# A change to a kernel

A Trainium2 kernel in raw Bass. Each change is traced through the code before it is run; then its result is given, and at the end why.

## The inputs

From the reference program:

~~~python
D_MODEL = 1024
BATCH = 1
SEQ = 512
DEPTH = 2
N_MEM = 256
HEAD_DIM = 64
N_MEM_HEADS = 4
MEM_WIDTH = N_MEM_HEADS * HEAD_DIM
CONV_WIDTH = D_MODEL - MEM_WIDTH
CONV_K = 3
N_Q_HEADS = CONV_WIDTH // HEAD_DIM
N_KV_HEADS = 4
GROUP = N_Q_HEADS // N_KV_HEADS
Q_WIDTH = N_Q_HEADS * HEAD_DIM
KV_WIDTH = N_KV_HEADS * HEAD_DIM
A_PROJ = 3 * CONV_WIDTH + MEM_WIDTH
B_PROJ = Q_WIDTH + MEM_WIDTH
WINDOW = 128
BLOCK = 128
REL_BUCKETS = 32
REL_MAX_DIST = 128
D_FF = ((8 * D_MODEL + 3 * 256 - 1) // (3 * 256)) * 256
N_A = DEPTH // 2
N_B = DEPTH - N_A
EPS = 1e-5
DEPTH_2 = 1
NSA_HEADS = 8
NSA_KV_GROUPS = 2
NSA_HEAD_DIM = 64
NSA_WIDTH = NSA_HEADS * NSA_HEAD_DIM
NSA_KV_WIDTH = NSA_KV_GROUPS * NSA_HEAD_DIM
CMP_LEN = 32
CMP_STRIDE = 16
CMP_HIDDEN = 256
SEL_BLOCK = 64
SEL_TOPN = 16
WINDOW_2 = 512
Q_BLOCK = 128
ROPE_THETA = 500000.0
ROPE_DIM = NSA_HEAD_DIM // 4
RET_HEADS = 4
RET_QK_DIM = 128
RET_V_DIM = 256
RET_QK_WIDTH = RET_HEADS * RET_QK_DIM
RET_CHUNK = 128
def setup_inputs(seed=0):
    out = dict(first_inputs(seed))
    for name, value in second_inputs(seed + 1).items():
        if name != "x":
            out[name + "_2"] = value
    return out
def setup_inputs(seed=0):
    import zlib
    import numpy as np
    out = dict(_drawn_inputs(seed))
    spreads = {}
    factors = {'kv_norm': 4.045,
     'b_sinks': 6.336,
     'mem_norm': 7.334,
     'b_nsa_gate_2': 8.0,
     'cmp_pe_k_2': 64.0,
     'cmp_pe_v_2': 8.0}
    for name, (base, spread) in spreads.items():
        noise = np.random.default_rng([zlib.crc32(name.encode()), seed]).standard_normal(out[name].shape)
        drawn = base * np.exp(spread * noise) if base else spread * noise
        out[name] = __import__('jax').numpy.asarray(drawn.astype(out[name].dtype))
    for name, factor in factors.items():
        out[name] = (out[name] * factor).astype(out[name].dtype)
    return out
~~~

## The kernel

This version passes the check below. Parts that the changes do not touch are left out, as marked.

~~~python
import math
import concourse.bass as bass
import numpy as np
from concourse import mybir
F32 = mybir.dt.float32
R32 = mybir.dt.float32r
BF16 = mybir.dt.bfloat16
ACT = mybir.ActivationFunctionType
ALU = mybir.AluOpType
AX = mybir.AxisListType
P = 128
S = 512
D = 1024
KT = D // P
NMEM = 256
HD = 64
# ... lines 17 to 19 left out
TB = S // P
# ... lines 21 to 26 left out
MASKED = -1.0e30
# ... lines 28 to 43 left out
N_SECOND = 176
N_GATE = 186
N_RET = 187
N_ZN = 203
# ... lines 48 to 53 left out
V_MIX0, V_MEM, V_FFN0, V_MIX1, V_FFN1, V_LAST, V_PRE, V_POST = range(8)
SQUARES = 9
LAST_DVE = 6
NCMP = 31
CLEN = 32
CSTRIDE = 16
GH = 4
RH = 4
RDV = 256
EMPTY = -1.0e29
TINY = float(np.finfo(np.float32).tiny)
def out_index(n):
    return n if n <= N_DOWN0 else n - 8 if n <= N_DOWN1 else n - 16
def build(nc, a, out):
    base = (nc.sbuf_base + 31) // 32 * 32
    top = [base]
    def at(name, shape, dtype, offset):
        return nc.alloc_sbuf_tensor_at(name, shape, dtype, offset=offset)
    def sb(name, shape, dtype=F32):
        size = int(np.prod(shape[1:])) * (2 if dtype == BF16 else 4)
        t = at(name, shape, dtype, top[0])
        top[0] += (size + 31) // 32 * 32
        return t
# ... lines 77 to 89 left out
    mv1 = sb("mv1", [P, 2, NMEM])
    ident = sb("ident", [P, P])
    ones = sb("ones", [P, P])
    gains = sb("gains", [P, 9, KT])
    conv_w = sb("conv_w", [P, CT, 3])
    sinks = sb("sinks", [P, 12])
    half = sb("half", [P, TB])
    acc2 = sb("acc2", [P, S])
# ... lines 98 to 113 stand in the diff
    rs = sb("rs", [P, TB])
    nmx = sb("nmx", [P, 2, TB])
    den = sb("den", [P, 2, TB])
    sq = at("sq", [P, 2, S], F32, tmp_at)
    sq2 = at("sq2", [P, 2, S], F32, tmp_at + 4096)
    g0 = top[0]
    K1 = 1024
# ... lines 121 to 156 left out
    qn = at("qn", [P, GH, S], F32, g0)
    ks = at("ks", [P, S], F32, g0 + 8 * K1)
    kw = at("kw", [P, S], F32, g0 + 10 * K1)
    windows = [at(f"windows{i}", [P, CLEN // 2, 2 * NCMP], F32, g0 + (12 + 8 * i) * K1) for i in range(2)]
    p_n = at("p_n", [P, 2, GH, S], F32, g0 + 12 * K1)
    rope_n = at("rope_n", [P, 2, S], F32, g0 + 28 * K1)
    rot_r = at("rot_r", [P, 2, S], F32, g0 + 28 * K1)
    vs = at("vs", [P, TB, P], F32, g0 + 32 * K1)
    vw = at("vw", [P, TB, P], F32, g0 + 34 * K1)
    rope_r = at("rope_r", [P, 2, S], F32, g0 + 36 * K1)
# ... lines 167 to 173 stand in the diff
    qr = at("qr", [P, RH, S], F32, g0 + 56 * K1)
    kr = at("kr", [P, RH, S], F32, g0 + 64 * K1)
    vr = at("vr", [P, TB, RH * RDV], F32, g0 + 72 * K1)
    ya_hi = at("ya_hi", [P, GH, S], R32, g0)
    ya_lo = at("ya_lo", [P, GH, S], R32, g0 + 8 * K1)
    decay = at("decay", [P, RH, S], F32, g0 + 16 * K1)
    att = at("att", [P, TB, S], F32, g0 + 24 * K1)
    on = at("on", [P, TB, RDV], F32, g0 + 32 * K1)
# ... lines 182 to 184 left out
    yb_lo = at("yb_lo", [P, KT, S], R32, g0 + 72 * K1)
    mg_hi = at("mg_hi", [P, KT, S], R32, g0)
    mg_lo = at("mg_lo", [P, KT, S], R32, g0 + 32 * K1)
# ... lines 188 to 194 stand in the diff
    raw_in = [sem(f"raw_in{i}") for i in range(RAW)]
    x_in = [sem(f"x_in{i}") for i in range(4)]
# ... lines 197 to 206 left out
    lin_read = sem("lin_read")
# ... lines 208 to 216 left out
    rstd_ready = sem("rstd_ready")
# ... lines 218 to 269 left out
    w1k_in = sem("w1k_in")
    w1v_in = sem("w1v_in")
# ... lines 272 to 275 left out
    turn_mm = sem("turn_mm")
    turn_ready = sem("turn_ready")
# ... lines 278 to 284 stand in the diff
    gate_mm = sem("gate_mm")
    gate_ready = sem("gate_ready")
    cm_scores = sem("cm_scores")
    cm_step = sem("cm_step")
    cm_exp = sem("cm_exp")
    cm_probs = sem("cm_probs")
# ... lines 291 to 302 left out
    oa_ready = sem("oa_ready")
# ... lines 304 to 325 left out
    scratch = nc.dram_tensor("rel_scratch", (12, P, NREL), F32, kind="Internal").ap()
# ... lines 327 to 337 left out
    NS = 16
    NS_FIRST, RT_FIRST = N_RET, N_ZN + 2
# ... lines 340 to 389 left out
    with nc.Block() as block:
        @block.sync
        def _(sp):
# ... lines 393 to 403 left out
            sp.dma_start(ident[:], a["ident"]).then_inc(const_in, 16)
# ... lines 405 to 425 left out
            for n in range(N_SECOND, N_GATE):
                if n == N_SECOND + RAW:
                    sp.wait_ge(lin_read, out_index(N_SECOND))
                    sp.dma_start(w1[:, 0], a["cmp_w1"][0]).then_inc(w1k_in, 16)
                if n == N_SECOND + RAW + 2:
                    sp.dma_start(w1[:, 1], a["cmp_w1"][1]).then_inc(w1v_in, 16)
# ... lines 432 to 449 left out
                sp.dma_start(out[:, k, :], x[:, k, :]).then_inc(out_done, 16)
            sp.wait_ge(out_done, 16 * KT)
# ... lines 452 to 457 stand in the diff
                pool.memset(acc[:], 0.0).then_inc(acc_ready, 1)
                pool.wait_ge(acc_ready, SQUARES * v + 1)
            def squares(v, cols=S):
                clear(v)
                for k in range(KT):
                    pool.wait_ge(sq_ready, KT * v + k + 1)
                    pool.wait_ge(acc_ready, SQUARES * v + 1 + k)
                    pool.tensor_tensor(acc[:, 0:cols], acc[:, 0:cols], sq[:, k % 2, 0:cols],
                                       ALU.add).then_inc(acc_ready, 1)
# ... lines 467 to 501 left out
            for k in range(KT):
                pool.wait_ge(sq_ready, KT * V_LAST + k + 1)
                pool.wait_ge(acc_ready, SQUARES * V_LAST + 1 + k)
                pool.tensor_tensor(acc[:], acc[:], sq[:, k % 2, :], ALU.add).then_inc(acc_ready, 1)
                pool.wait_ge(sq2_ready, k + 1)
                pool.wait_ge(acc2_ready, k + 1)
                pool.tensor_tensor(acc2[:], acc2[:], sq2[:, k % 2, :], ALU.add).then_inc(acc2_ready, 1)
            power(V_LAST)
            pool.wait_ge(norm_var, V_PRE + 1)
            pool.tensor_tensor(rs2[:], var[:], half[:], ALU.pow).then_inc(norm_pow, 1)
            for i, n in enumerate(m for t in range(N_SECOND, N_END) for m in handled(t) if m in ROPE):
                kind, dst = ROPE[n]
                pool.wait_ge(rope_in, 16 * 2)
                pool.wait_ge(lin_read, out_index(n) + 1)
# ... lines 516 to 520 left out
                pool.tensor_tensor(dst, dst, turned, ALU.add).then_inc(rope_ready, 1)
# ... lines 522 to 526 left out
            pool.wait_ge(rstd_ready, V_POST + 1)
            pool.wait_ge(x1_ready, KT)
            for k in range(LAST_DVE, KT):
                pool.tensor_tensor(yg[:, k, :], yg[:, k, :], rstd[:], ALU.mult).then_inc(fin_gain2, 1)
                pool.wait_ge(fin_gain2, k - LAST_DVE + 1)
                pool.tensor_tensor(x[:, k, :], x[:, k, :], yg[:, k, :], ALU.add).then_inc(out_part2, 1)
        @block.scalar
        def _(act):
# ... lines 535 to 556 left out
            def spread(v, dst, cols=S):
                act.wait_ge(norm_spread, v + 1)
                act.activation(dst, ps[:, stat_bank, 0:cols], ACT.Copy).then_inc(rstd_ready, 1)
            def residual(k, q, v, g, slot, first=False):
                act.wait_ge(lin_read, q + 1)
# ... lines 562 to 692 left out
            act.wait_ge(lin_read, out_index(N_QM1))
            act.wait_ge(table_out, 16)
            rows = bass.AP(tensor=scratch.tensor, offset=scratch.offset + P - 1,
                           ap=[[NREL - 1, P], [P * NREL, 12], [1, 256]])
            act.dma_start(bias[:], rows).then_inc(bias_in, 16)
# ... lines 698 to 747 left out
            act.wait_ge(lin_read, out_index(N_SECOND))
            act.dma_start(rope_n[:], a["rope"][0]).then_inc(rope_in, 16)
            act.dma_start(rope_r[:], a["rope"][1]).then_inc(rope_in, 16)
            def ns_exps(u):
                b, g, br, keys = ns_unit(u)
                act.wait_ge(ns_max, u + 1)
                if u >= 2:
                    act.wait_ge(ns_turned, GH * (u - 1))
# ... lines 756 to 759 left out
            def ns_normalise(u):
                keys = ns_unit(u)[3]
                act.wait_ge(ns_den, 2 * u + 2)
                act.wait_ge(ns_exp, GH * u + GH)
# ... lines 764 to 766 left out
            def ns_evac(u, js):
# ... lines 768 to 770 left out
                for j in js:
                    act.wait_ge(ns_turned, GH * u + j + 1)
# ... lines 773 to 775 left out
            def ns_out(u):
                b, g, br, keys = ns_unit(u)
                if g and br:
                    act.wait_ge(ns_pv, u + 1)
                    act.activation(oa[:, :, b * P:(b + 1) * P],
                                   ps[:, 1, :].rearrange("p (j t) -> p j t", j=GH), ACT.Copy)\
                        .then_inc(oa_ready, 1)
# ... lines 783 to 785 left out
            def gate_strip(n, func):
                e = gated_index(n)
                act.wait_ge(lin_read, out_index(n) + 1)
# ... lines 789 to 819 left out
            for n in range(N_SECOND, N_END):
# ... lines 821 to 833 left out
                if NS_FIRST < n <= NS_FIRST + NS:
                    ns_evac(n - 1 - NS_FIRST, (2, 3))
                if n == NS_FIRST + NS:
                    ns_out(NS - 1)
                if n == N_SECOND + 3:
# ... lines 839 to 851 stand in the diff
                    act.activation(tmp[0:24, 2, :], tmp[0:24, 2, :], ACT.Sigmoid, bias=gate_b[:])\
# ... lines 853 to 862 stand in the diff
                    act.wait_ge(ns_turned, GH * NS)
                    act.dma_start(decay[:], a["decay"]).then_inc(decay_in, 16)
# ... lines 865 to 869 left out
        def _(dve):
# ... lines 871 to 881 left out
            def variance(v, eps, tiles=TB):
                dve.wait_ge(norm_sum, v + 1)
                dve.tensor_scalar(var[:, 0:tiles], ps[:, stat_bank, 0:tiles], 1.0 / D, eps,
                                  ALU.mult, ALU.add).then_inc(norm_var, 1)
# ... lines 886 to 891 left out
            def scaled(n, bank, dst, factor=None):
# ... lines 893 to 897 left out
                ins.then_inc(lin_read, 1)
            def memory_scaled(n, bank, dst):
                dve.wait_ge(blk_done, n + 1)
                dve.tensor_tensor(dst, ps[:, bank, 0:NMEM], rmem[:], ALU.mult).then_inc(lin_read, 1)
            def residual(k, n, bank):
                dve.wait_ge(blk_done, n + 1)
                dve.tensor_tensor(x[:, k, :], x[:, k, :], ps[:, bank, :], ALU.add).then_inc(lin_read, 1)
            def mem_maxima(layer, i):
                u = 4 * layer + i
                dve.wait_ge(mem_scores, u + 1)
                dve.tensor_reduce(nmx[:, u % 2, :], ps[:, 2:4, :].rearrange("p k (b m) -> p (k b) m", b=2),
                                  AX.X, ALU.max, negate=True).then_inc(mem_max, 1)
            def mem_normalise(layer, i):
                u, pm = 4 * layer + i, (pm0, pm1)[layer]
                dve.wait_ge(mem_exp, 4 * u + 4)
                dve.reciprocal(den[:, u % 2, :], den[:, u % 2, :]).then_inc(mem_rden, 1)
# ... lines 914 to 949 left out
            def l0_epilogue(n):
                bank = bank_of(n)
# ... lines 952 to 968 left out
                elif what == 1:
                    scaled(n, bank, v_s[:])
                    dve.wait_ge(lin_read, n + 1)
                    dve.tensor_tensor(v_s[:], v_s[:], u_s[:], ALU.mult).then_inc(conv_step, 1)
# ... lines 973 to 975 left out
                    for back in (1, 2):
                        dve.wait_ge(conv_step, 5 * i + 1 + back)
                        dve.scalar_tensor_tensor(y_s[:, back:S], v_s[:, 0:S - back],
                                                 conv_w[:, i, 2 - back:3 - back], y_s[:, back:S],
                                                 ALU.mult, ALU.add).then_inc(conv_step, 1)
                else:
                    scaled(n, bank, u_s[:])
                    dve.wait_ge(lin_read, n + 1)
                    dve.tensor_tensor(y_s[:], y_s[:], u_s[:], ALU.mult).then_inc(conv_step, 1)
# ... lines 985 to 992 left out
            for n in range(N_QM0, N_OUT0 + 1):
                if n in (1, 2, 3, 4, 5, 9):
                    split(n + 1, KT * P)
                if n == 4:
                    dve.wait_ge(rstd_ready, 1)
                    for m in range(3):
                        l0_epilogue(m)
                if n == 9:
                    dve.wait_ge(rstd_ready, 2)
# ... lines 1002 to 1028 left out
            def ffn(layer, n0, v, q0):
                def body(i, first=False, last=False):
                    for j in range(2):
# ... lines 1032 to 1045 left out
                        dve.tensor_tensor(tmp[:, 2 * j + 1, :], tmp[:, 2 * j, :], tmp[:, 2 * j + 1, :],
                                          ALU.mult).then_inc(gu_ready, 1)
# ... lines 1048 to 1082 left out
            def sw_maxima(u):
# ... lines 1084 to 1098 left out
                dve.tensor_reduce(nmx[:, u % 2, 0:GROUP], s_sw[:, u % 2, :, 0:1 + keys], AX.X, ALU.max,
                                  negate=True).then_inc(sw_max, 1)
            def sw_normalise(u):
                keys = sw_unit(u)[3]
                dve.wait_ge(sw_exp, GROUP * (u + 1))
                dve.reciprocal(den[:, u % 2, 0:GROUP], den[:, u % 2, 0:GROUP]).then_inc(sw_den, 1)
                dve.wait_ge(sw_den, u + 1)
                some = GROUP - 1
                dve.tensor_tensor(p_sw[:, u % 2, 0:some, 1:1 + keys], p_sw[:, u % 2, 0:some, 1:1 + keys],
                                  den[:, u % 2, 0:some].unsqueeze(2).to_broadcast([P, some, keys]),
                                  ALU.mult).then_inc(sw_probs, 1)
# ... lines 1110 to 1134 left out
            for n in range(N_QM1, N_OUT1 + 1):
                if n == N_QM1 + 2:
                    diagonal(V_MIX1)
                    split(n + 1, KT * P)
                    dve.wait_ge(rstd_ready, V_MIX1 + 1)
# ... lines 1140 to 1162 left out
            def rotate(n):
                kind, i = ROPE[n][0], turned_before(n)[0]
                dve.wait_ge(rope_in, 16 * 2)
                if kind:
                    dve.wait_ge(lin_read, out_index(n) + 1)
# ... lines 1168 to 1171 left out
                    dve.tensor_tensor(dst[HD:P], src[0:HD], sin[0:HD], ALU.mult).then_inc(rope_sin, 1)
# ... lines 1173 to 1175 left out
                dve.tensor_tensor(strip_of(n), ps[:, turn_bank(n), :], (rope_n, rope_r)[kind][:, 1, :],
                                  ALU.mult).then_inc(rope_sin, 1)
# ... lines 1178 to 1181 left out
            def windows_of(i):
                if i == 0:
                    dve.wait_ge(rope_ready, 1)
                else:
                    dve.wait_ge(lin_read, out_index(N_SECOND + 1) + 1)
                dve.wait_ge(small2_in, 16 * 5)
                for g in range(2):
                    for odd in range(2):
                        of, to = slice(HD * g, HD * g + HD), slice(HD * odd, HD * odd + HD)
                        src = (kcr, vcr)[i][of].rearrange("p (c l o) -> p l c o", l=CSTRIDE // 2, o=2)
                        for w in range(2):
                            ls = slice(CSTRIDE // 2 * w, CSTRIDE // 2 * (w + 1))
                            place = pe2[of, i, odd, ls].unsqueeze(2).to_broadcast([HD, CSTRIDE // 2, NCMP])
# ... lines 1195 to 1223 stand in the diff
                dve.tensor_reduce(nmx[:, u % 2, :], ps[:, 2:6, 0:keys], AX.X, ALU.max, negate=True)\
                    .then_inc(ns_max, 1)
            def ns_normalise(u):
                b, g, br, keys = ns_unit(u)
                dve.wait_ge(ns_exp, GH * u + GH)
                dve.reciprocal(den[:, u % 2, :], den[:, u % 2, :]).then_inc(ns_den, 1)
                dve.wait_ge(ns_den, 2 * u + 1)
                dve.wait_ge(gate_ready, 1)
                dve.tensor_tensor(den[:, u % 2, :], den[:, u % 2, :],
                                  gate_n[:, b, 12 * g + 1 + br:12 * g + 12:3], ALU.mult).then_inc(ns_den, 1)
# ... lines 1234 to 1237 left out
            def ns_evac(u):
# ... lines 1239 to 1241 left out
                dve.wait_ge(ns_turned, GH * u + 1)
                dve.tensor_copy(pT_n[:, 0:b + 1, 0:P], ps[:, 6, 0:keys].rearrange("p (c t) -> p c t", t=P))\
                    .then_inc(ns_pTd, 1)
            def cmp_evac(u):
                if ns_unit(u)[2]:
                    dve.wait_ge(cm_turned, u // 2 + 1)
                    dve.tensor_copy(pT_c[:], ps[0:NCMP, 6, :]).then_inc(cm_pT, 1)
# ... lines 1249 to 1270 left out
            def ret_norm(h):
# ... lines 1272 to 1274 left out
                for ic in range(TB):
                    dve.tensor_scalar(on[:, ic, :], ret_bank(ic), bn2[:, h % 2, ic, 0:1],
                                      bn2[:, h % 2, ic, 1:2], ALU.subtract, ALU.mult).then_inc(rt_norm, 1)
# ... lines 1278 to 1283 left out
            def epilogue(n):
                bank, q = bank_of(n), out_index(n)
# ... lines 1286 to 1289 left out
                elif n == N_GATE:
                    dve.wait_ge(blk_done, n + 1)
                    dve.tensor_tensor(tmp[0:24, 2, :], ps[0:24, bank, :], rstd[0:24, :], ALU.mult)\
                        .then_inc(lin_read, 1)
# ... lines 1294 to 1302 left out
                elif n < N_MA or N_ZR <= n < N_MB:
                    i = n - N_ZN if n < N_MA else n - N_ZR
                    scaled(n, bank, t)
                    if n < N_MA:
                        dve.wait_ge(oa_ready, TB)
# ... lines 1308 to 1312 left out
                    dve.tensor_tensor(t, t, o, ALU.mult).then_inc(prod_ready, 1)
                    left_over(k, t, hi[:, i, :], lo[:, i, :])
                elif n < N_ZR:
# ... lines 1316 to 1318 left out
                    else:
                        dve.wait_ge(blk_done, n + 1)
                        dve.wait_ge(gated, e + 1)
                        dve.tensor_tensor(merged[:, i, :], t, ps[:, bank, :], ALU.mult).then_inc(lin_read, 1)
                elif n < N_FIN:
# ... lines 1324 to 1326 left out
                    else:
                        dve.wait_ge(blk_done, n + 1)
                        dve.wait_ge(gated, e + 1)
                        dve.tensor_tensor(t, t, ps[:, bank, :], ALU.mult).then_inc(lin_read, 1)
                        dve.wait_ge(lin_read, q + 1)
                        dve.tensor_tensor(t, t, merged[:, i, :], ALU.add).then_inc(prod_ready, 1)
                        left_over(12 + i, t, mg_hi[:, i, :], mg_lo[:, i, :])
            for n in range(N_SECOND, N_END):
                if n == N_SECOND + 3:
                    dve.wait_ge(rstd_ready, V_LAST + 1)
                    epilogue(N_SECOND)
                    epilogue(N_SECOND + 1)
                if n == N_RET + 1:
# ... lines 1340 to 1351 stand in the diff
                    ret_statistics(n - RT_FIRST - 1)
                if N_SECOND < n < N_END - 1:
                    split(n + 1, width(n + 1))
                if short(n):
# ... lines 1356 to 1361 stand in the diff
                    dve.wait_ge(norm_sum, V_PRE + 1)
                    variance(V_LAST, EPS_A)
                if n == N_SECOND + 2:
                    dve.wait_ge(norm_sum, V_PRE + 1)
                    dve.wait_ge(norm_pow, V_LAST + 1)
                    dve.tensor_tensor(rs3[:], rs[:], rs[:], ALU.mult).then_inc(pre_step, 1)
                    dve.wait_ge(pre_step, 1)
                    dve.tensor_tensor(rs3[:], rs3[:], ps[:, stat_bank, TB:2 * TB], ALU.mult)\
                        .then_inc(pre_step, 1)
                    dve.wait_ge(pre_step, 2)
                    dve.tensor_scalar(var[:], rs3[:], 1.0 / D, EPS_B, ALU.mult, ALU.add).then_inc(norm_var, 1)
                    dve.wait_ge(norm_pow, V_PRE + 1)
                    dve.tensor_tensor(rs2[:], rs2[:], rs[:], ALU.mult).then_inc(pre_step, 1)
                    dve.wait_ge(pre_step, 3)
                    diagonal(V_LAST, rs=rs2)
                if n == N_SECOND + 3:
                    dve.wait_ge(norm_spread, V_LAST + 1)
                    diagonal(V_PRE)
                for m in handled(n):
                    (rotate if m in ROPE else turn)(m)
                if N_SECOND + 4 <= n < N_SECOND + 12:
                    k = n - N_SECOND - 4
                    dve.wait_ge(rstd_ready, V_PRE + 1)
                    dve.scalar_tensor_tensor(x[:, k, :], x[:, k, :], gains[:, G_FINAL, k:k + 1], r1[:],
# ... lines 1386 to 1400 stand in the diff
                    ret_mask(n - RT_FIRST)
                if RT_FIRST + 1 <= n < RT_FIRST + 1 + RH:
# ... lines 1403 to 1407 left out
            dve.wait_ge(rstd_ready, V_POST + 1)
            dve.wait_ge(x1_ready, KT)
            for k in range(LAST_DVE):
# ... lines 1411 to 1413 left out
                dve.tensor_tensor(x[:, k, :], x[:, k, :], yg[:, k, :], ALU.add).then_inc(out_part, 1)
        @block.tensor
        def _(pe):
            def strip(n, hi, lo, bank, kt=KT, k0=0, cols=S, slot=None, start=True, stop=True,
                      ready=None, rows=P, late=None,
                      aside=None):
# ... lines 1420 to 1491 left out
            for n in range(N_QM0, N_OUT0):
# ... lines 1493 to 1500 left out
                if n == 8:
                    pe.wait_ge(rstd_ready, 1)
# ... lines 1503 to 1505 left out
                if N_MEMKV + 6 <= n <= N_MEMKV + 9:
                    t = n - N_MEMKV - 6
                    pe.wait_ge(lin_read, n - 1)
# ... lines 1509 to 1515 left out
                if n == N_CONV + 1:
                    pe.wait_ge(lin_read, N_CONV)
# ... lines 1518 to 1521 left out
                if last:
                    pe.wait_ge(lin_read, last[-1] + 1)
# ... lines 1524 to 1530 left out
            def out_phase(n0, late):
                for m in range(KT):
                    n = n0 + m
                    pe.wait_ge(lin_read, out_index(n) - (1 if m else 0))
                    strip(n, y_hi, y_lo, out_bank(n), late=None if m else late)
            def ffn(n0, v, q0, count):
                def body(i, first=False):
                    for j in range(4):
# ... lines 1539 to 1543 left out
                        if not first:
                            pe.wait_ge(lin_read, i * 4 + (q0 + j - 3))
# ... lines 1546 to 1550 left out
            def down(layer, n0, q0):
                with pe.Fori(0, KT // 2, 1) as i:
                    for j in range(2):
                        n = i * 4 + (n0 + 2 * j)
                        pe.wait_ge(lin_read, i * 2 + (q0 + j - 1))
# ... lines 1556 to 1564 left out
            def sw_scores_of(u):
# ... lines 1566 to 1572 left out
                else:
                    pe.wait_ge(mem_exp, 32)
                    pe.wait_ge(lin_read, out_index(N_Q + 2) + 1)
                if u == NSW // 2:
                    pe.wait_ge(lin_read, out_index(N_OUT1 - 1) + 1)
# ... lines 1578 to 1596 left out
            def sw_values(u):
# ... lines 1598 to 1602 left out
                elif s == 0:
                    pe.wait_ge(lin_read, out_index(N_OUT1 - (1 if u else 3)) + 1)
# ... lines 1605 to 1616 left out
            for n in range(N_QM1, N_OUT1):
# ... lines 1618 to 1621 left out
                if n in (N_KV + 4, N_KV + 5):
                    t = n - N_KV - 4
                    pe.wait_ge(lin_read, out_index(N_KV + 2 + t) + 1)
                    pe.wait_ge(vn_ready, t) if t else pe.wait_ge(rstd_ready, V_MIX1 + 1)
# ... lines 1626 to 1628 left out
                if n == N_Q - 1:
                    pe.wait_ge(lin_read, out_index(N_Q - 1))
# ... lines 1631 to 1637 left out
                if last:
                    pe.wait_ge(lin_read, out_index(last[-1]) + 1)
# ... lines 1640 to 1650 left out
            def exchange(n):
                i = turned_before(n)[0]
                pe.wait_ge(lin_read, out_index(n) + 1)
                pe.matmul(ps[:, turn_bank(n), :], perm[:, ROPE[n][0], :], strip_of(n), start=True, stop=True)\
                    .then_inc(rope_mm, 1)
            def turn(n):
                pe.wait_ge(lin_read, out_index(n) + 1)
                for b in range(TB):
                    ins = pe.transpose(ps[:, turn_bank(n), b * P:(b + 1) * P],
                                       strip_of(n)[:, b * P:(b + 1) * P], ident[:])
                ins.then_inc(turn_mm, 1)
            def bank_read(n):
                if n in ROPE:
# ... lines 1664 to 1708 stand in the diff
                if u:
                    pe.wait_ge(ns_exp, GH * u)
                for j in range(GH):
                    pe.matmul(ps[:, 2 + j, 0:keys], qn[r, j, b * P:(b + 1) * P], (ks, kw)[br][r, 0:keys],
                              start=True, stop=False)
                    ins = pe.matmul(ps[:, 2 + j, b * P:keys], ident_b, causal, start=False, stop=True)
                ins.then_inc(ns_scores, 1)
            def ns_turn(u, js):
                b, g, br, keys = ns_unit(u)
                pe.wait_ge(*((ns_probs_d, u + 1) if js[0] == 0 else (ns_probs_a, 2 * u + 2)))
                for j in js:
                    if j >= 2:
                        pe.wait_ge(*((ns_pTd, u + 1) if j == 2 else (ns_pTa, 3 * u + 1)))
                    for c in range(b + 1):
                        ins = pe.transpose(ps[:, 6 + j % 2, c * P:(c + 1) * P],
                                           p_n[:, u % 2, j, c * P:(c + 1) * P], ident[:])
                    ins.then_inc(ns_turned, 1)
# ... lines 1726 to 1741 stand in the diff
                                    start=(br == 0 and c == 0), stop=False)
                if br:
                    pe.wait_ge(cm_pT, u // 2 + 1)
                    ins = pe.matmul(o, vc[:, g, :], pT_c[:], start=False, stop=True)
# ... lines 1746 to 1787 left out
            def beside_ns(n, k):
                u = n - 1 - NS_FIRST
                if k == 0 and ns_unit(u)[2]:
                    cmp_turn(u)
                if n == NS_FIRST + NS and k == 2:
                    ns_values(NS - 1)
                if k == 2 and on_tensor(n):
                    pe.wait_ge(ns_pTa, 3 * u + 3)
                    turns(n)
            for n in range(N_SECOND, N_END):
# ... lines 1798 to 1808 left out
                if n == N_SECOND + 4:
                    pe.wait_ge(rstd_ready, V_LAST + 1)
# ... lines 1811 to 1814 left out
                if n == N_RET + 1:
                    pe.wait_ge(gate_sig, 1)
                    bank_read(N_SECOND + 9)
                    for b in range(TB):
                        ins = pe.transpose(ps[:, 6, 24 * b:24 * b + 24], tmp[0:24, 2, b * P:(b + 1) * P],
                                           ident[0:24, 0:24])
                    ins.then_inc(gate_mm, 1)
                if NS_FIRST < n <= NS_FIRST + NS:
                    u = n - 1 - NS_FIRST
# ... lines 1824 to 1830 stand in the diff
                            pe.wait_ge(cm_pT, u // 2)
                        for m in on_tensor(n - 1):
                            bank_read(m)
                        ns_turn(u, (0, 1))
                        if u < NS - 1:
                            ns_scores_of(u + 1)
# ... lines 1837 to 1851 stand in the diff
                    bank_read(N_ZN - 1)
                if RT_FIRST + 2 <= n < RT_FIRST + 2 + RH:
# ... lines 1854 to 1861 left out
                elif last:
                    pe.wait_ge(lin_read, out_index(last[-1]) + 1)
                if n == N_MA + 1:
                    pe.wait_ge(zl_ready, GH)
                if n == N_MB + 1:
                    pe.wait_ge(zl_ready, GH + KT)
                if n == N_FIN:
                    strip(n, mg_hi, mg_lo, bank_of(n), ready=(zl_ready, GH + KT))
                elif n > N_FIN:
                    strip(n, mg_hi, mg_lo, bank_of(n))
                elif N_MA <= n < N_ZR and (n - N_MA) % 2:
                    strip(n, ya_hi, ya_lo, bank_of(n), kt=GH)
                elif n >= N_MB and (n - N_MB) % 2:
                    strip(n, yb_hi, yb_lo, bank_of(n))
# ... lines 1876 to 1886 stand in the diff
def strips(w):
    k, n = w.shape
# ... lines 1889 to 1891 left out
def head_order():
    return np.concatenate([np.arange(h * HD, (h + 1) * HD) for p in zip(LOW, HIGH) for h in p])
# ... lines 1894 to 1912 left out
def rotary_tables():
# ... lines 1914 to 1918 left out
    for d in range(P):
        if d % HD < 16:
            ang = (pos * inv_n[d % 8]).astype(np.float32)
            out[0, d, 0], out[0, d, 1] = np.cos(ang), np.sin(ang) * (-1 if d % HD < 8 else 1)
# ... lines 1923 to 1925 left out
def mask_table():
    q, k = np.arange(P)[:, None], np.arange(P)[None, :]
# ... lines 1928 to 1934 stand in the diff
    diff = (np.arange(S)[None, :] - np.arange(P)[:, None]).astype(np.float32)
    out = np.exp(np.maximum(diff, 0)[:, None, :] * log_g[None, :, None]) * (diff >= 0)[:, None, :]
# ... lines 1937 to 2004 left out
~~~

## The check

Each version is built for the chip and then run in the instruction-level simulator with its race detector on. The run must end, and the outputs must be finite and agree with the reference within bounds. A version can fail by a data race, a semaphore race, a deadlock, NaN or inf, wrong values, a read of memory that it has not written, or a refusal by the build. The simulator fills memory that was never written with NaN and refuses most reads of bytes that still belong to an earlier tile. The race detector takes semaphore waits and drains, with what follows from them, as order. Queue order serves between TensorE's matmuls and transposes, except in the row-tile case below; on another engine it does not order a compute instruction's write after an earlier compute instruction's read, whatever the distance. It also counts as data races, when nothing orders them, two engines on one PSUM bank and 32-partition quadrant, reads included; two matmuls from different row tiles of one tiling mode into one bank and quadrant; and two Pool instructions in which different Q7 cores both read or both write the same 16 partitions, the cores being counted from each operand's start partition. A wait on an engine's compute instruction covers its earlier compute instructions. Most reads of SBUF or PSUM bytes last written under another tensor's name are refused, padding included.

## Change 1, to the kernel above

~~~diff
--- before.py
+++ after.py
@@ -98,16 +98,16 @@
     perm = sb("perm", [P, 2, P])
     w2 = sb("w2", [P, 2, 2, HD])
     pe2 = sb("pe2", [P, 2, 2, CLEN // 2])
-    masks = sb("masks", [P, 2 * P + TB * GH * NCMP], BF16)
+    masks = sb("masks", [P, 2 * P + TB * NCMP], BF16)
     gate_n = sb("gate_n", [P, TB, 24])
-    hid = sb("hid", [P, 2, 2 * NCMP])
-    kc = sb("kc", [P, NCMP])
+    hid = sb("hid", [P, 2, 2, 2 * NCMP])
+    kc = sb("kc", [P, 2 * NCMP])
     vc = sb("vc", [NCMP, 2, HD])
     gate_b = sb("gate_b", [24, 1])
     rs2 = sb("rs2", [P, TB])
     rs3 = sb("rs3", [P, TB])
-    nm16 = sb("nm16", [P, 16])
-    d16 = sb("d16", [P, 16])
+    nm32 = sb("nm32", [P, 32])
+    d32 = sb("d32", [P, 32])
     bn6 = sb("bn6", [P, TB, 6])
     bn2 = sb("bn2", [P, 2, TB, 2])
     var = sb("var", [P, TB])
@@ -167,7 +167,8 @@
     kcr = at("kcr", [P, S], F32, g0 + 40 * K1)
     vcr = at("vcr", [P, S], F32, g0 + 42 * K1)
     oa = at("oa", [P, GH, S], F32, g0 + 40 * K1)
-    p_c = at("p_c", [P, 2, 16, NCMP], F32, g0 + 48 * K1)
+    hidT = at("hidT", [P, 256], F32, g0 + 16 * K1)
+    p_c = at("p_c", [P, 2, GH * 2, 2, NCMP], F32, g0 + 48 * K1)
     pT_c = at("pT_c", [NCMP, GH * P], F32, g0 + 52 * K1)
     r1 = at("r1", [P, S], F32, g0 + 54 * K1)
     w1 = at("w1", [P, 2, CLEN // 2, 256], F32, g0 + 56 * K1)
@@ -188,7 +189,7 @@
     yg = at("yg", [P, KT, S], F32, g0 + 16 * K1)
     ident_b = masks[:, 0:P]
     causal = masks[:, P:2 * P]
-    mask_c = masks[:, 2 * P:]
+    mask_c = masks[:, 2 * P:].rearrange("p (b c) -> p b c", b=TB)
     ps = nc.alloc_psum_tensor("ps", [P, 8, S], F32)
     def sem(name):
         return nc.alloc_semaphore(name)
@@ -278,7 +279,10 @@
     windows_ready = sem("windows_ready")
     cmp_hidden = sem("cmp_hidden")
     cmp_gelu = sem("cmp_gelu")
+    cmp_turned = sem("cmp_turned")
+    cmp_hid = sem("cmp_hid")
     cmp_mm = sem("cmp_mm")
+    kc_clear = sem("kc_clear")
     cmp_ready = sem("cmp_ready")
     x1_ready = sem("x1_ready")
     gate_sig = sem("gate_sig")
@@ -452,6 +456,7 @@
         @block.gpsimd
         def _(pool):
             pool.memset(ones[:], 1.0).then_inc(ones_ready, 1)
+            pool.memset(kc[:], 0.0).then_inc(kc_clear, 1)
             def clear(v):
                 if v:
                     pool.wait_ge(norm_sum, v)
@@ -839,13 +844,12 @@
                     spread(V_LAST, rstd[:])
                 if n == N_SECOND + 4:
                     spread(V_PRE, r1[:])
-                if n in (N_SECOND + 6, N_SECOND + 8):
-                    i = (n - N_SECOND - 6) // 2
-                    act.wait_ge(cmp_hidden, i + 1)
-                    if i:
-                        act.wait_ge(cmp_mm, 1)
-                    act.activation(hid[:], ps[:, 7 if i else 4, 0:4 * NCMP].rearrange("p (m c) -> p m c", m=2),
-                                   ACT.Gelu_apprx_tanh).then_inc(cmp_gelu, 1)
+                if n == N_SECOND + 8:
+                    act.wait_ge(cmp_hidden, 1)
+                    for i in range(2):
+                        rows = slice(HD * i, HD * i + 2 * NCMP)
+                        act.activation(hidT[rows, :], ps[rows, 4, 0:256], ACT.Gelu_apprx_tanh)\
+                            .then_inc(cmp_gelu, 1)
                 if n == N_RET:
                     act.wait_ge(small2_in, 16 * 5)
                     act.wait_ge(lin_read, out_index(N_GATE) + 1)
@@ -853,10 +857,9 @@
                         .then_inc(gate_sig, 1)
                 if NS_FIRST <= n < NS_FIRST + NS:
                     ns_exps(n - NS_FIRST)
-                if NS_FIRST <= n < NS_FIRST + 2:
-                    g = n - NS_FIRST
-                    act.wait_ge(cm_step, 3 * g + 3)
-                    act.activation(p_c[:, g], p_c[:, g], ACT.Exp).then_inc(cm_exp, 1)
+                if n == NS_FIRST:
+                    act.wait_ge(cm_step, 3)
+                    act.activation(p_c[:], p_c[:], ACT.Exp).then_inc(cm_exp, 1)
                 if NS_FIRST < n < NS_FIRST + NS:
                     ns_normalise(n - NS_FIRST)
                 if n == RT_FIRST - 1:
@@ -1195,29 +1198,32 @@
                             dve.tensor_tensor(windows[i][to, ls, g * NCMP:(g + 1) * NCMP],
                                               src[:, :, w:w + NCMP, odd], place, ALU.add)\
                                 .then_inc(windows_ready, 1)
-            def cmp_maxima(g):
-                s = ps[:, 7, 0:16 * NCMP].rearrange("p (k c) -> p k c", c=NCMP)
-                dve.wait_ge(cm_scores, g + 1)
-                dve.tensor_reduce(nm16[:], s, AX.X, ALU.max, negate=True).then_inc(cm_step, 1)
-                dve.wait_ge(cm_step, 3 * g + 1)
-                dve.tensor_scalar(nm16[:], nm16[:], -EMPTY, None, ALU.min).then_inc(cm_step, 1)
-                dve.wait_ge(cm_step, 3 * g + 2)
-                dve.tensor_tensor(p_c[:, g], s, nm16[:].unsqueeze(2).to_broadcast([P, 16, NCMP]), ALU.add)\
-                    .then_inc(cm_step, 1)
-            def cmp_normalise(g):
-                dve.wait_ge(cm_exp, g + 1)
-                dve.tensor_reduce(d16[:], p_c[:, g], AX.X, ALU.add).then_inc(cm_probs, 1)
-                dve.wait_ge(cm_probs, 5 * g + 1)
-                dve.tensor_scalar(d16[:], d16[:], TINY, None, ALU.max).then_inc(cm_probs, 1)
-                dve.wait_ge(cm_probs, 5 * g + 2)
-                dve.reciprocal(d16[:], d16[:]).then_inc(cm_probs, 1)
-                dve.wait_ge(cm_probs, 5 * g + 3)
+            def cmp_maxima():
+                s = ps[:, 1:8:6, 0:16 * NCMP].rearrange("p h (k c) -> p h k c", c=NCMP)
+                nm = nm32[:].rearrange("p (h k) -> p h k", h=2)
+                dve.wait_ge(cm_scores, 1)
+                dve.tensor_reduce(nm, s, AX.X, ALU.max, negate=True).then_inc(cm_step, 1)
+                dve.wait_ge(cm_step, 1)
+                dve.tensor_scalar(nm32[:], nm32[:], -EMPTY, None, ALU.min).then_inc(cm_step, 1)
+                dve.wait_ge(cm_step, 2)
+                dve.tensor_tensor(p_c[:].rearrange("p h k g c -> p h (k g) c"), s,
+                                  nm.unsqueeze(3).to_broadcast([P, 2, 16, NCMP]), ALU.add).then_inc(cm_step, 1)
+            def cmp_normalise():
+                p = p_c[:].rearrange("p h k g c -> p (h k g) c")
+                dve.wait_ge(cm_exp, 1)
+                dve.tensor_reduce(d32[:], p, AX.X, ALU.add).then_inc(cm_probs, 1)
+                dve.wait_ge(cm_probs, 1)
+                dve.tensor_scalar(d32[:], d32[:], TINY, None, ALU.max).then_inc(cm_probs, 1)
+                dve.wait_ge(cm_probs, 2)
+                dve.reciprocal(d32[:], d32[:]).then_inc(cm_probs, 1)
+                dve.wait_ge(cm_probs, 3)
                 dve.wait_ge(gate_ready, 1)
-                w = d16[:].rearrange("p (b j) -> p b j", b=TB)
-                dve.tensor_tensor(w, w, gate_n[:, :, 12 * g:12 * g + 12:3], ALU.mult).then_inc(cm_probs, 1)
-                dve.wait_ge(cm_probs, 5 * g + 4)
-                dve.tensor_tensor(p_c[:, g], p_c[:, g], d16[:].unsqueeze(2).to_broadcast([P, 16, NCMP]),
-                                  ALU.mult).then_inc(cm_probs, 1)
+                w = d32[:].rearrange("p (b j g) -> p b j g", b=TB, j=GH)
+                gates = gate_n[:].rearrange("p b (g j r) -> p b j g r", g=2, j=GH)[:, :, :, :, 0]
+                dve.tensor_tensor(w, w, gates, ALU.mult).then_inc(cm_probs, 1)
+                dve.wait_ge(cm_probs, 4)
+                dve.tensor_tensor(p, p, d32[:].unsqueeze(2).to_broadcast([P, 32, NCMP]), ALU.mult)\
+                    .then_inc(cm_probs, 1)
             def ns_maxima(u):
                 keys = ns_unit(u)[3]
                 dve.wait_ge(ns_scores, u + 1)
@@ -1340,12 +1346,9 @@
                     dve.wait_ge(gate_mm, 1)
                     dve.tensor_copy(gate_n[:], ps[:, 6, 0:24 * TB].rearrange("p (b c) -> p b c", b=TB))\
                         .then_inc(gate_ready, 1)
-                    cmp_maxima(1)
                     ns_normalise(0)
                 if n >= N_SECOND + 3 and not short(n):
                     epilogue(n - 1)
-                if n == N_RET:
-                    cmp_maxima(0)
                 if NS_FIRST < n <= NS_FIRST + NS:
                     ns_evac(n - 1 - NS_FIRST)
                 if RT_FIRST + 1 <= n < RT_FIRST + 1 + RH:
@@ -1356,6 +1359,8 @@
                     epilogue(n - 1)
                 if NS_FIRST <= n < NS_FIRST + NS:
                     ns_maxima(n - NS_FIRST)
+                if n == NS_FIRST:
+                    cmp_maxima()
                 if NS_FIRST < n <= NS_FIRST + NS:
                     cmp_evac(n - 1 - NS_FIRST)
                 if n == N_SECOND + 1:
@@ -1386,15 +1391,21 @@
                                              ALU.mult, ALU.mult).then_inc(x1_ready, 1)
                 if n in (N_SECOND + 5, N_SECOND + 6):
                     windows_of(n - N_SECOND - 5)
-                if n == N_SECOND + 7:
+                if n == N_SECOND + 9:
+                    dve.wait_ge(cmp_turned, 1)
+                    dve.tensor_copy(hid[:].rearrange("p i m c -> p (i m c)"), ps[:, 7, 0:8 * NCMP])\
+                        .then_inc(cmp_hid, 1)
+                if n == N_GATE:
                     dve.wait_ge(cmp_mm, 1)
-                    dve.tensor_copy(kc[:], ps[:, 4, P:P + NCMP]).then_inc(cmp_ready, 1)
-                if n == N_SECOND + 9:
-                    dve.wait_ge(cmp_mm, 2)
-                    dve.tensor_copy(vc[:], ps[0:NCMP, 7, P:2 * P].rearrange("p (g d) -> p g d", g=2))\
+                    dve.wait_ge(kc_clear, 1)
+                    for g in range(2):
+                        rows = slice(HD * g, HD * g + HD)
+                        dve.tensor_copy(kc[rows, g * NCMP:(g + 1) * NCMP], ps[rows, 4, 256:256 + NCMP])\
+                            .then_inc(cmp_ready, 1)
+                    dve.tensor_copy(vc[:], ps[0:NCMP, 7, 256:256 + P].rearrange("p (g d) -> p g d", g=2))\
                         .then_inc(cmp_ready, 1)
-                if NS_FIRST < n <= NS_FIRST + 2:
-                    cmp_normalise(n - 1 - NS_FIRST)
+                if n == NS_FIRST + 1:
+                    cmp_normalise()
                 if NS_FIRST < n < NS_FIRST + NS:
                     ns_normalise(n - NS_FIRST)
                 if RT_FIRST <= n < RT_FIRST + RH:
@@ -1664,45 +1675,52 @@
                     pe.wait_ge(rope_ready, read_of(n)[0])
                 else:
                     pe.wait_ge(turn_ready, read_of(n)[1])
-            def hidden(i, k):
-                if k == 0:
-                    pe.wait_ge((w1k_in, w1v_in)[i], 16)
-                    pe.wait_ge(windows_ready, 8 * (i + 1))
-                    pe.wait_ge(rstd_ready, V_PRE + 1)
-                m = k // 4
-                for l in range(k % 4 * CLEN // 8, (k % 4 + 1) * CLEN // 8):
-                    ins = pe.matmul(ps[:, (4, 7)[i], m * 2 * NCMP:(m + 1) * 2 * NCMP],
-                                    w1[:, i, l, m * P:(m + 1) * P], windows[i][:, l, :],
-                                    start=(l == 0), stop=(l == CLEN // 2 - 1))
-                if k == KT - 1:
-                    ins.then_inc(cmp_hidden, 1)
-            def compressed(i):
-                pe.wait_ge(cmp_gelu, i + 1)
-                for g in range(2):
+            def hidden():
+                pe.wait_ge(w1k_in, 16)
+                pe.wait_ge(w1v_in, 16)
+                pe.wait_ge(windows_ready, 16)
+                for l in range(CLEN // 2):
+                    for i in range(2):
+                        ins = pe.matmul(ps[HD * i:HD * i + 2 * NCMP, 4, 0:256], windows[i][:, l, :], w1[:, i, l, :],
+                                        start=(l == 0), stop=(l == CLEN // 2 - 1))
+                ins.then_inc(cmp_hidden, 1)
+            def hidden_turn():
+                pe.wait_ge(cmp_gelu, 2)
+                pe.wait_ge(rstd_ready, V_PRE + 1)
+                for i in range(2):
+                    rows = slice(HD * i, HD * i + 2 * NCMP)
                     for m in range(2):
-                        inner = hid[:, m, g * NCMP:(g + 1) * NCMP]
-                        if i == 0:
-                            o = ps[HD * g:HD * g + HD, 4, P:P + NCMP]
-                            ins = pe.matmul(o, w2[:, 0, m, :], inner, start=(m == 0), stop=(m == 1))
-                        else:
-                            o = ps[0:NCMP, 7, P + g * HD:P + (g + 1) * HD]
-                            ins = pe.matmul(o, inner, w2[:, 1, m, :], start=(m == 0), stop=(m == 1))
+                        c = (2 * i + m) * 2 * NCMP
+                        ins = pe.transpose(ps[:, 7, c:c + 2 * NCMP], hidT[rows, m * P:(m + 1) * P],
+                                           ident[rows, rows])
+                ins.then_inc(cmp_turned, 1)
+            def compressed():
+                pe.wait_ge(cmp_hid, 1)
+                for i in range(2):
+                    for g in range(2):
+                        for m in range(2):
+                            inner = hid[:, i, m, g * NCMP:(g + 1) * NCMP]
+                            if i == 0:
+                                o = ps[HD * g:HD * g + HD, 4, 256:256 + NCMP]
+                                ins = pe.matmul(o, w2[:, 0, m, :], inner, start=(m == 0), stop=(m == 1))
+                            else:
+                                o = ps[0:NCMP, 7, 256 + g * HD:256 + (g + 1) * HD]
+                                ins = pe.matmul(o, inner, w2[:, 1, m, :], start=(m == 0), stop=(m == 1))
                 ins.then_inc(cmp_mm, 1)
-            def cmp_scores(g, at):
-                if at == 0:
-                    if g == 0:
-                        pe.wait_ge(cmp_ready, 2)
-                        bank_read(N_SECOND + 7)
-                    else:
-                        pe.wait_ge(cm_step, 3)
-                    pe.matmul(ps[:, 7, 0:16 * NCMP], ident_b, mask_c, start=True, stop=False)
-                for k in range(16 * at // KT, 16 * (at + 1) // KT):
-                    b, j = k // GH, k % GH
-                    ins = pe.matmul(ps[:, 7, k * NCMP:(k + 1) * NCMP],
-                                    qn[HD * g:HD * g + HD, j, b * P:(b + 1) * P], kc[HD * g:HD * g + HD, :],
-                                    start=False, stop=(k == 15))
-                if at == KT - 1:
-                    ins.then_inc(cm_scores, 1)
+            def cmp_scores():
+                pe.wait_ge(cmp_ready, 3)
+                bank_read(N_SECOND + 7)
+                pe.wait_ge(lin_read, out_index(N_SECOND + 9) + 1)
+                for h, bank in enumerate((1, 7)):
+                    pe.matmul(ps[:, bank, 0:16 * NCMP].rearrange("p (b k c) -> p b k c", b=2, k=8), ident_b,
+                              mask_c[:, 2 * h:2 * h + 2, :].unsqueeze(2).to_broadcast([P, 2, 8, NCMP]),
+                              start=True, stop=False)
+                    for k in range(2 * GH):
+                        b, j = 2 * h + k // GH, k % GH
+                        ins = pe.matmul(ps[:, bank, 2 * k * NCMP:2 * (k + 1) * NCMP],
+                                        qn[:, j, b * P:(b + 1) * P], kc[:],
+                                        start=False, stop=(k == 2 * GH - 1))
+                ins.then_inc(cm_scores, 1)
             def ns_scores_of(u):
                 b, g, br, keys = ns_unit(u)
                 r = slice(HD * g, HD * g + HD)
@@ -1726,16 +1744,17 @@
             def cmp_turn(u):
                 b, g, br, keys = ns_unit(u)
                 pe.wait_ge(ns_pTa, 3 * u + 2)
-                pe.wait_ge(cm_probs, 5 * (g + 1))
+                pe.wait_ge(cm_probs, 5)
                 for j in range(GH):
-                    ins = pe.transpose(ps[0:NCMP, 6, j * P:(j + 1) * P], p_c[:, g, b * GH + j, :], ident[:])
+                    ins = pe.transpose(ps[0:NCMP, 6, j * P:(j + 1) * P], p_c[:, b // 2, b % 2 * GH + j, g, :],
+                                       ident[:])
                 ins.then_inc(cm_turned, 1)
             def ns_values(u):
                 b, g, br, keys = ns_unit(u)
                 pe.wait_ge(ns_pTd, u + 1)
                 pe.wait_ge(ns_pTa, 3 * u + 3)
                 if g == 0 and br == 0:
-                    pe.wait_ge(oa_ready, b) if b else pe.wait_ge(cmp_ready, 2)
+                    pe.wait_ge(oa_ready, b) if b else pe.wait_ge(cm_step, 3)
                 o = ps[HD * g:HD * g + HD, 1, :]
                 for c in range(b + 1):
                     ins = pe.matmul(o, (vs, vw)[br][:, c, g * HD:(g + 1) * HD], pT_n[:, c, :],
@@ -1824,7 +1843,7 @@
                     if u == 0:
                         pe.wait_ge(gate_ready, 1)
                         ns_scores_of(1)
-                        pe.wait_ge(cm_step, 6)
+                        pe.wait_ge(cm_step, 3)
                         ns_turn(0, (0, 1))
                     else:
                         if ns_unit(u - 1)[2]:
@@ -1837,15 +1856,18 @@
                     ns_turn(u, (2, 3))
                 if n == NS_FIRST:
                     pe.wait_ge(lin_read, out_index(N_GATE) + 1)
-                    pe.wait_ge(cmp_ready, 2)
+                    pe.wait_ge(cmp_ready, 3)
                     bank_read(N_SECOND + 8)
                     ns_scores_of(0)
+                    cmp_scores()
                 if not NS_FIRST < n <= NS_FIRST + NS:
                     turns(n)
-                if n == N_SECOND + 7:
-                    compressed(0)
+                if n == N_SECOND + 8:
+                    hidden()
                 if n == N_SECOND + 9:
-                    compressed(1)
+                    hidden_turn()
+                if n == N_GATE:
+                    compressed()
                 if n == RT_FIRST:
                     pe.wait_ge(ns_exp, GH * NS)
                     pe.wait_ge(oa_ready, TB)
@@ -1876,11 +1898,7 @@
                 else:
                     strip(n, a_hi, a_lo, bank_of(n), ready=(a_lo_ready, 4 * KT) if n == N_SECOND else None,
                           rows=24 if n == N_GATE else P,
-                          aside=(lambda k, n=n: beside_ns(n, k)) if NS_FIRST < n <= NS_FIRST + NS else
-                          {N_SECOND + 6: lambda k: hidden(0, k),
-                           N_SECOND + 8: lambda k: hidden(1, k),
-                           N_GATE: lambda k: cmp_scores(0, k),
-                           N_RET: lambda k: cmp_scores(1, k)}.get(n))
+                          aside=(lambda k, n=n: beside_ns(n, k)) if NS_FIRST < n <= NS_FIRST + NS else None)
             post_sums(KT - 2)
             post_sums(KT - 1)
             spread(V_POST)
@@ -1928,7 +1946,7 @@
     causal = np.where(k <= q, 0.0, MASKED)
     t = np.arange(TB)[None, :, None, None] * P + np.arange(P)[:, None, None, None]
     end = np.arange(NCMP)[None, None, None, :] * CSTRIDE + CLEN - 1
-    cmp = np.where(end <= t, 0.0, MASKED) + np.zeros((P, TB, GH, NCMP))
+    cmp = np.where(end <= t, 0.0, MASKED)
     return np.concatenate([np.eye(P), causal, cmp.reshape(P, -1)], 1).astype(mybir.dt.np(BF16))
 def decays():
     log_g = np.log(np.float32(1.0) - np.float32(2.0) ** (np.float32(-5.0) - np.arange(RH, dtype=np.float32)))
~~~

### Trace

1. The hunks in order.
   - Buffers: `masks` shrinks to 2P + TB·NCMP. `hid` becomes [P,2,2,62], `kc` [P,62], and `nm16`/`d16` become `nm32`/`d32`.
   - `hidT` is new at g0+16K. `p_c` becomes [P,2,8,2,31], and `mask_c` is viewed as (b c).
   - Semaphores `cmp_turned`, `cmp_hid` and `kc_clear` are new.
   - Pool clears `kc`.
   - ACT: one Gelu pass in two halves (bank 4 to `hidT`) at N_SECOND+8, and one Exp over `p_c` at NS_FIRST.
   - DVE: one `cmp_maxima` over banks 1 and 7, and one `cmp_normalise`. A `hid` copy from bank 7 is at N_SECOND+9, and the `kc`/`vc` copies from banks 4 and 7 are at N_GATE.
   - PE: `hidden`, `hidden_turn` and `compressed` at N_SECOND+8, N_SECOND+9 and N_GATE. `cmp_scores` is at NS_FIRST, on banks 1 and 7. `cmp_turn` and the `ns_values` wait change, and the asides go.
   - Host: the mask loses its GH axis.

2. Space and overlays. `masks` falls from 752·2 = 1504 to 380·2 = 760 bytes. `hid` grows by 496, `kc` by 124 and `nm32`+`d32` by 128, so the total barely moves. `hidT` covers 16K..17K. `windows0` takes 16·62·4 = 3968 bytes from 12K and ends below 16K, and `windows1` starts at 20K. `p_n` covers `hidT`, but its first write waits `ns_max`, which follows `ns_scores`, which PE issues after `hidden_turn`. What held 16K..17K in earlier phases is in left-out lines.

3. `hidden()`. The output is `ps[HD*i:HD*i+62, 4, 0:256]` from `windows[i][:, l, :]` (K=128, M=62) and `w1[:, i, l, :]` (N=256). i=0 writes partitions 0..61 (quadrants 0, 1) and i=1 writes 64..125 (quadrants 2, 3). Could the interleaved starts clear each other's written-bits? A start clears the bank only on the quadrants it writes, and the two pairs are disjoint, so both sums survive. The operands span all 128 rows, so these are different column tiles, which may share a bank.

4. The removed wait `rstd_ready, V_PRE + 1` in `hidden`: does anything else supply it? `windows_ready, 16` needs DVE's `windows_of(1)` at N_SECOND+6. DVE waited `rstd_ready, V_PRE + 1` at N_SECOND+4, so the order follows from there.

5. Gelu. ACT reads rows 0..61 and 64..125 of bank 4 after `cmp_hidden` 1, which sits on the last matmul (l=15, i=1). It increments `cmp_gelu` twice and PE waits 2. The four unwritten rows of `hidT` are never read by `hidT[rows, ...]`.

6. `hidden_turn()`, run by hand. `rows = slice(HD * i, HD * i + 2 * NCMP)`.
   - i=0, m=0: input `hidT[0:62, 0:128]`, identity `ident[0:62, 0:62]`, output `ps[:, 7, 0:62]`.
   - i=0, m=1: same rows, output columns 62..123.
   - i=1, m=0: input `hidT[64:126, 0:128]`, identity `ident[64:126, 64:126]`, output `ps[:, 7, 124:186]`.
   - i=1, m=1: columns 186..247.

   The columns are disjoint and the 248 total matches the DVE copy of 8·31. On which part of the array does each run? The Trainium skill's TensorE page says the row position comes from where the operands start in SBUF. With 62 contraction rows, i=0 occupies the 64-row tile at row 0 and i=1 the 64-row tile at row 64. All four outputs span partitions 0..127 of bank 7, so they share every quadrant.

7. Is there a wait between i=0 and i=1? The loop body holds only `pe.transpose(...)`, and the single `ins.then_inc(cmp_turned, 1)` comes after both loops. The waits `cmp_gelu, 2` and `rstd_ready` precede the loops. The Trainium skill's PSUM page says different row tiles may not access one bank at once and software must synchronize them; two such writes into one bank and quadrant raise a collision. A transpose is a matmul with a mode bit, so it falls under this. The check exempts exactly this case from TensorE queue order. Transposes (i=0, m=1) and (i=1, m=0) are adjacent, in the same 64-row mode and on different row tiles, into bank 7 in all four quadrants with nothing ordering them.

8. Does the surrounding code permit such pairs elsewhere? The removed `cmp_scores` used `qn[HD*g:...]` into bank 7 for both g, but its g=1 half began with `pe.wait_ge(cm_step, 3)`. `ns_scores_of(u)` alternates rows 0 and 64 into banks 2..5, and `if u: pe.wait_ge(ns_exp, GH * u)` stands between. Each of those pairs has a wait, and the new one has none.

9. `compressed()`: K=128 throughout. The i=0 outputs use partition halves of bank 4, the i=1 outputs disjoint columns of bank 7 in sequence, and each group closes before the next starts. `cmp_mm` reaches 1 if the increment closes the i loop; at the printed indentation it sits inside `for i`, giving 2. DVE waits `cmp_mm, 1` and then reads bank 7 for `vc`.

10. That indentation matters. The context line `ins.then_inc(cmp_mm, 1)` is at 16 spaces, inside `for i in range(2):` at 16? The `for i` line is itself at 16 spaces, so the increment is level with it and runs once, after both i. Step 9's value of 2 is wrong. `cmp_mm` 1 covers all eight matmuls, and the DVE reads are ordered.

11. `kc`: Pool zeroes it, DVE waits `kc_clear` and writes the two diagonal blocks. `cmp_ready` reaches 3 with `vc`. Scores against a block-diagonal `kc` give (g c) per (b, j), 62 columns, and 8·62 = 496 ≤ 512. The mask view [2,8,31] matches. These matmuls use all 128 rows, so no row-tile pair arises. Bank 1's old reader is covered by `lin_read ... N_SECOND + 9`, if that strip uses bank 1 (left out).

12. Softmax layout: h, k, g map to b = 2h + k//4, j = k%4, which agrees with `"(b j g)"`, with the gates' strides 24, 3, 12 and with `cmp_turn`'s index. `cm_step` ends at 3 and `cm_probs` at 5, as waited. The Exp operand has four contiguous free dimensions. Whether the builder folds them is not printed.

13. Progress. At NS_FIRST, PE issues scores 0 and the compressed scores before the strip. DVE takes `ns_maxima(0)` then `cmp_maxima`, and ACT takes exps then Exp. No cycle appears.

14. Weighing. The fault in steps 6 and 7 lies on every schedule, because no wait separates the two row tiles, and it is met at N_SECOND+9, before the rearranged softmax. The remaining doubts (turn banks, AP dimensions) rest on unseen lines. The forecast is a data race on PSUM bank 7 between the row-0 and row-64 transposes.

Verdict before the run: it fails with a data race (chance of passing: 8 in 100).

### Result

The version failed with a data race.

~~~text
PsumBankConflict: PSUM bank conflict (core 0): PE WRITE(ps) and the earlier PE WRITE(ps) both use PSUM bank 7, partitions 0-31, and nothing orders them: the earlier instruction is PE instruction #5097 and engine PE is only synchronized with PE instructions through #5070. PSUM collision: two Tensor Engine matmuls from different row tiles (stationary operands at SBUF partitions 0 and 64, tiling mode 64x128) write the same PSUM bank quadrant (partitions 0-127 and 0-127) without ordering. The PE array runs different row tiles of one tiling mode concurrently; on trn2 this is NRT error 1004 (PSUM_COLLISION) at 4 or more fp32 columns per matmul and silently wrong sums at 1-2 columns.
Prior Instruction I-7799 :  PE Matmult out=[dt.float32@ps_set+3646:[[4096, 128], [1, 62]]] in=[dt.float32@ident_61_set:[[128, 62], [1, 62]], dt.float32@hidT_138_set+128:[[256, 62], [1, 128]]] start_tensor_calc=True stop_tensor_calc=True is_transpose=True tile_size=(64, 128) tile_position=(0, 0) 
Current Instruction I-7800 :  PE Matmult out=[dt.float32@ps_set+3708:[[4096, 128], [1, 62]]] in=[dt.float32@ident_61_set+8256:[[128, 62], [1, 62]], dt.float32@hidT_138_set+16384:[[256, 62], [1, 128]]] start_tensor_calc=True stop_tensor_calc=True is_transpose=True tile_size=(64, 128) tile_position=(64, 0) 
~~~

## Trying a fix

Step 7 found it. Prior I-7799 is `hidden_turn` at i=0, m=1 (tile position (0, 0)); current I-7800 is i=1, m=0 ((64, 0)); both write bank 7. The repair tried here makes the second pair wait for the first pair's completion.

~~~diff
--- before.py
+++ after.py
@@ -1393,5 +1393,5 @@
                     windows_of(n - N_SECOND - 5)
                 if n == N_SECOND + 9:
-                    dve.wait_ge(cmp_turned, 1)
+                    dve.wait_ge(cmp_turned, 2)
                     dve.tensor_copy(hid[:].rearrange("p i m c -> p (i m c)"), ps[:, 7, 0:8 * NCMP])\
                         .then_inc(cmp_hid, 1)
@@ -1690,9 +1690,11 @@
                 for i in range(2):
                     rows = slice(HD * i, HD * i + 2 * NCMP)
+                    if i:
+                        pe.wait_ge(cmp_turned, 1)
                     for m in range(2):
                         c = (2 * i + m) * 2 * NCMP
                         ins = pe.transpose(ps[:, 7, c:c + 2 * NCMP], hidT[rows, m * P:(m + 1) * P],
                                            ident[rows, rows])
-                ins.then_inc(cmp_turned, 1)
+                    ins.then_inc(cmp_turned, 1)
             def compressed():
                 pe.wait_ge(cmp_hid, 1)
~~~

The wait covers both row-0 transposes before either row-64 transpose starts. The second increment comes after that wait, so the first count is safe, and DVE now waits for 2, which covers all four. PE waits only on work already issued, so no cycle arises. The remaining risk is a fault the first one hid: the strip and turn banks beside banks 1, 4 and 7 rest on left-out lines. A pass is more likely than not. Chance of passing: 77 in 100.

The patched version passed the check.

The run confirms that one wait on `cmp_turned` between the row tiles ends the race, and that nothing it had hidden fails this check; the patched version was not run on a chip. The patch cures the fault and keeps the whole change. It gives up the overlap of the row-0 and row-64 transposes, which may not share bank 7.

## Why change 1 failed

The deciding rule is in the Trainium skill's PSUM page and in the message: different row tiles may not use one bank and quadrant at once, and software must order them; disjoint columns do not help. Before the change no such transposes existed: `hidden` used all 128 rows, and the wait on `cm_step` parted the two halves of `cmp_scores`. A chip would be harmed: the message gives NRT error 1004 at 4 or more fp32 columns per matmul, and each of these transposes writes 62.

The trace in hindsight. Steps 6 and 7 decided it and hold. Step 9 is false in "giving 2": `ins.then_inc(cmp_mm, 1)` stands level with `for i in range(2):` and fires once, so `cmp_mm` reaches 1, as step 10 corrects. Step 11 left bank 1's earlier reader to unseen lines and step 12 left the Exp operand with four free dimensions open. The patched version keeps both as they were and passed, so under this check neither is a fault; the same holds for the two-bank `tensor_reduce`. Step 8 relied on `ns_unit`, which is not printed, for its alternation of rows.

To carry over. When small matmuls or transposes are moved onto operands starting at different partitions (0 and 64 here) with fewer contraction rows than the array, list each one's row tile and output bank and quadrants. Writes from two row tiles of one tiling mode into one bank and quadrant need a wait or an explicit drain that orders them, even with disjoint columns.
